# A change to a kernel

A Trainium2 kernel in raw Bass. Each change is traced through the code before it is run; then its result is given, and at the end why.

## The inputs

From the reference program:

~~~python
D_MODEL = 1024
BATCH = 1
SEQ = 512
DEPTH = 1
DEC_BATCH = 8
DEC_SEQ = 4
PAST_LEN = 4096
PAGE_SIZE = 128
HEAD_DIM = 64
MIX_WIDTH = D_MODEL
ML_WIDTH = D_MODEL // 4
ML_HEADS = ML_WIDTH // HEAD_DIM
ML_CHUNK = 64
LRU_WIDTH = D_MODEL // 4
LRU_BLOCKS = LRU_WIDTH // HEAD_DIM
LRU_C = 8.0
CONV_W = 4
NSA_WIDTH = MIX_WIDTH - ML_WIDTH - LRU_WIDTH
NSA_HEADS = NSA_WIDTH // HEAD_DIM
NSA_KV_HEADS = 2
NSA_REP = NSA_HEADS // NSA_KV_HEADS
NSA_KV_WIDTH = NSA_KV_HEADS * HEAD_DIM
CMP_BLK = 32
CMP_HID = 2 * HEAD_DIM
SLC_BLK = 64
N_SEL = 16
WINDOW = 512
WIN_QBLK = 128
SEL_QBLK = 128
FORCE_BONUS = 100.0
XA_HEADS = 4
XA_HEAD_DIM = 128
XA_INNER = XA_HEADS * XA_HEAD_DIM
N_MEM = 256
N_GROUPS = 4
EXP_PER_GROUP = 4
N_EXPERTS = N_GROUPS * EXP_PER_GROUP
EXP_FF = 256
TOP_FINE = 2
EPS = 1e-6
NEG = -1e30
IN_NAMES = ('ml_q', 'ml_k', 'ml_v', 'ml_o', 'ml_i', 'ml_f', 'lru_x', 'lru_g', 'nsa_q', 'k_cmp', 'v_cmp', 'k_slc', 'v_slc', 'k_win', 'v_win', 'nsa_gate')
~~~

The reference program's inputs, by name, type and shape:

~~~text
x_prompt: float32 [1, 512, 1024]
x_sample: float32 [8, 4, 1024]
cache_nsa_kv: float32 [1, 320, 128, 4, 2, 64]
state_nsa_win: float32 [1, 8, 512, 2, 2, 64]
state_mlstm_C: float32 [1, 8, 4, 64, 64]
state_mlstm_n: float32 [1, 8, 4, 64]
state_mlstm_m: float32 [1, 8, 4]
state_rglru_h: float32 [1, 8, 256]
state_rglru_conv: float32 [1, 8, 3, 256]
cache_mem_kv: float32 [1, 8, 256, 2, 4, 128]
page_table: int32 [8, 32]
mem_prompt: float32 [1, 256, 1024]
norm_mix: float32 [1, 1024]
w_in: float32 [1, 1024, 2848]
ml_i_bias: float32 [1, 4]
ml_f_bias: float32 [1, 4]
conv_w: float32 [1, 4, 256]
conv_b: float32 [1, 256]
lru_wa: float32 [1, 4, 64, 64]
lru_ba: float32 [1, 256]
lru_wx: float32 [1, 4, 64, 64]
lru_bx: float32 [1, 256]
lru_lambda: float32 [1, 256]
phi_w1: float32 [1, 2, 2048, 128]
phi_b1: float32 [1, 2, 128]
phi_w2: float32 [1, 2, 128, 64]
cmp_pos: float32 [1, 2, 32, 64]
mix_norm: float32 [1, 1024]
w_out: float32 [1, 1024, 1024]
norm_xa: float32 [1, 1024]
norm_mem: float32 [1, 1024]
xa_wq: float32 [1, 1024, 512]
xa_wkv: float32 [1, 1024, 1024]
xa_wo: float32 [1, 512, 1024]
norm_ffn: float32 [1, 1024]
router_gw: float32 [1, 1024, 4]
router_gb: float32 [1, 4]
router_ew: float32 [1, 1024, 16]
router_eb: float32 [1, 16]
exp_w_gate: float32 [1, 16, 1024, 256]
exp_w_up: float32 [1, 16, 1024, 256]
exp_w_down: float32 [1, 16, 256, 1024]
final_norm: float32 [1024]
~~~

## The kernel

This version passes the check below. Parts that the changes do not touch are left out, as marked.

~~~python
from contextlib import ExitStack
import numpy as np
import concourse.bass as bass
from concourse import mybir
F32 = mybir.dt.float32
I32 = mybir.dt.int32
F32R = mybir.dt.float32r
ALU = mybir.AluOpType
ACT = mybir.ActivationFunctionType
AX = mybir.AxisListType.X
P = 128
D = 1024
KT = D // P
TP = 512
NB, ST = 8, 4
TS = NB * ST
NT = TP + TS
QT = TP // P
# ... lines 19 to 27 left out
XH, XD, NM = 4, 128, 256
# ... lines 29 to 32 left out
NPR = NSL // 2
LOADS = [0, 1, 2]
# ... lines 35 to 38 left out
HALF = NT // 2
EPS = 1e-6
NEG = -1e30
RING = 4
# ... lines 43 to 46 left out
V_MIX, V_XA, V_MEM, V_FFN, V_FIN, V_Y, V_CW, V_CB, V_BA, V_BX, V_LAM, V_PB, V_END = \
# ... lines 48 to 57 left out
        NCST = _at
    CONST[_name] = (_at, _n)
    _at += _n
NCONST = _at
# ... lines 62 to 129 left out
    def __init__(self, eng, sem, base=0):
        self.eng, self.sem, self.base, self.n = eng, sem, base, 0
    def step(self, ins):
        self.n += 1
        ins.then_inc(self.sem, 1)
        self.eng.wait_ge(self.sem, self.base + self.n)
# ... lines 136 to 147 left out
def build(nc, I, O, K):
    with ExitStack() as ctx:
        sem = Semaphores(nc)
        def sb(name, shape, dt=F32):
            return ctx.enter_context(nc.sbuf_tensor(name, shape, dt))
        bank = [ctx.enter_context(nc.psum_tensor(f"bank{n}", [P, 512], F32)) for n in range(8)]
        gemm_big, gemm_small = bank[0:2], bank[2:4]
        work = bank[4:8]
        cst = sb("cst", [P, NCST])
        vecT = sb("vecT", [P, V_END])
        xT = sb("xT", [P, KT, NT])
        ring = sb("ring", [P, RING, KT, P])
        yT = sb("yT", [P, KT, NT])
        memtok = sb("memtok", [P, 2, 2 * XH * XD])
        def const(name, rows=P):
            o, n = CONST[name]
            return cst[0:rows, o:o + n]
        ident = const("ident")
        w_loaded = [sem(f"w_loaded{u}") for u in range(RING)]
        w_high, w_split = sem("w_high"), [sem(f"w_split{p}") for p in range(2)]
        w_done = [sem(f"w_done{p}") for p in range(2)]
        out_taken = [sem(f"out_taken{p}") for p in range(2)]
        stage, first, dmas = {}, RING, 0
# ... lines 171 to 174 left out
        def slot_free(sp, name, it, u):
            sp.wait_ge(w_done[u % 2], stage[name][0] // 2 + 2 * it + u // 2 - 1)
        def split(dve, x, high, low, high_sem, n):
            dve.tensor_copy(high, x).then_inc(high_sem, 1)
            dve.wait_ge(high_sem, n)
            return dve.tensor_tensor(low, x, high.bitcast(F32), ALU.subtract)
# ... lines 181 to 201 left out
        def halves(par, width=NT):
            if width <= TP:
                return [(gemm_big[par][:, 0:width], 0)]
            return [(gemm_big[par][:, 0:HALF], 0), (gemm_small[par][:, 0:HALF], HALF)]
        def product(pe, outs, w, x, start, stop):
            (w_hi, w_lo), (x_hi, x_lo) = w, x
            for m, (a, c) in enumerate(((w_lo, x_hi), (w_hi, x_lo), (w_hi, x_hi))):
                for out, at in outs:
                    mm = pe.matmul(out, a, c[:, at:at + out.shape[1]], start=start and m == 0, stop=stop and m == 2)
            return mm
        def pe_gemm(pe, name, n_tiles, kts, rhs, parts, x_before, width=NT, between=None):
            o2 = stage[name][0] // 2
            with pe.Fori(0, n_tiles // RING) as it:
                for u in range(RING):
                    par = u % 2
                    if between and u == 1:
                        between(it)
                    pe.wait_ge(w_split[par], it * 2 + (o2 + u // 2 + 1))
                    pe.wait_ge(out_taken[par], it * 2 + (o2 + u // 2))
                    for k in range(kts):
                        pe.wait_ge(x_split, x_before + k + 1)
                        mm = product(pe, halves(par, width), [x[:, par, k, :] for x in parts], rhs(k),
                                     k == 0, k == kts - 1)
                    mm.then_inc(w_done[par], 1)
        def output_here(eng, name, it, u):
            eng.wait_ge(w_done[u % 2], it * 2 + stage[name][0] // 2 + u // 2 + 1)
        def act_copy(act, dst, par, n=NT):
# ... lines 229 to 231 left out
        def dve_copy(dve, dst, par, n=NT):
# ... lines 233 to 240 left out
        std_ready, rstd_ready, norm_ready = sem("std_ready"), sem("rstd_ready"), sem("norm_ready")
        sums = work[2:4]
        spare = sb("spare", [1, 8])
        stdt = sb("stdt", [P, NT])
        def norm_act(act, k, x, out, width=NT, after=None):
            for t in range(KT):
                if after:
                    act.wait_ge(out_taken[t % 2], stage[after][0] // 2 + t // 2 + 1)
                act.activation(out[:, t, 0:width], x[:, t, 0:width], ACT.Square).then_inc(sq_ready, 1)
        def norm_root(act, k, width=NT):
            act.wait_ge(ss_ready, k + 1)
            if k:
                act.wait_ge(norm_ready, KT * k)
            w = min(width, HALF)
            if width > HALF:
                act.activation(stdt[:, HALF:NT], sums[1][:, 0:HALF], ACT.Sqrt, bias=const("eps"), scale=1.0 / D)
            act.activation(stdt[:, 0:w], sums[0][:, 0:w], ACT.Sqrt, bias=const("eps"),
                           scale=1.0 / D).then_inc(std_ready, 1)
        def norm_high(act, k, out, parts, width=NT):
            for t in range(KT):
                act.wait_ge(norm_ready, KT * k + t + 1)
                act.activation(parts[0][:, t, 0:width], out[:, t, 0:width], ACT.Copy).then_inc(x_high, 1)
        def norm_pe(pe, k, out, width=NT):
            w = min(width, HALF)
            if k:
                pe.wait_ge(std_ready, k)
            for t in range(KT):
                pe.wait_ge(sq_ready, KT * k + t + 1)
                ends = dict(start=(t == 0), stop=(t == KT - 1))
                if width > HALF:
                    pe.matmul(sums[1][:, 0:HALF], const("ones"), out[:, t, HALF:NT], **ends)
                mm = pe.matmul(sums[0][:, 0:w], const("ones"), out[:, t, 0:w], **ends)
            mm.then_inc(ss_ready, 1)
# ... lines 274 to 281 left out
        x_high, x_split, x_cuts = sem("x_high"), sem("x_split"), [0]
        def split_x(dve, x, parts, tiles_, width=NT):
# ... lines 284 to 287 left out
        def norm_split(dve, k, x, gain, out, parts, width=NT):
            before = x_cuts[0]
            dve.wait_ge(std_ready, k + 1)
            dve.reciprocal(stdt[:, 0:width], stdt[:, 0:width]).then_inc(rstd_ready, 1)
            dve.wait_ge(rstd_ready, k + 1)
            for t in range(KT + 2):
                if t < KT:
                    dve.scalar_tensor_tensor(out=out[:, t, 0:width], in0=x[:, t, 0:width],
                                             scalar=vecT[:, gain + t:gain + t + 1], in1=stdt[:, 0:width],
                                             op0=ALU.mult, op1=ALU.mult).then_inc(norm_ready, 1)
                if t >= 2:
                    dve.wait_ge(x_high, before + t - 1)
                    dve.tensor_tensor(parts[1][:, t - 2, 0:width], out[:, t - 2, 0:width],
                                      parts[0][:, t - 2, 0:width].bitcast(F32), ALU.subtract).then_inc(x_split, 1)
            x_cuts[0] += KT
# ... lines 303 to 305 left out
        def store(eng, dst, src, scattered=False):
# ... lines 307 to 334 left out
            turned, turned_out = sem("turned"), sem("turned_out")
# ... lines 336 to 488 left out
        def s4(name, shape):
            return state.enter_context(nc.sbuf_tensor(name, shape, F32))
# ... lines 491 to 551 left out
        with ExitStack() as c3:
            def t3(name, shape):
                return c3.enter_context(nc.sbuf_tensor(name, shape, F32))
# ... lines 555 to 703 left out
                    def step(x, t):
                        return x[:, :, TP:NT].rearrange("p k (b t) -> p k b t", t=ST)[:, :, :, t]
# ... lines 706 to 724 left out
        with ExitStack() as c4:
            def t4(name, shape):
                return c4.enter_context(nc.sbuf_tensor(name, shape, F32))
# ... lines 728 to 1105 left out
        with ExitStack() as c5:
            def t5(name, shape):
                return c5.enter_context(nc.sbuf_tensor(name, shape, F32))
# ... lines 1109 to 1219 left out
        with ExitStack() as c6:
            def t6(name, shape):
                return c6.enter_context(nc.sbuf_tensor(name, shape, F32))
# ... lines 1223 to 1390 left out
        with ExitStack() as c7:
            def t7(name, shape, dt=F32):
                return c7.enter_context(nc.sbuf_tensor(name, shape, dt))
            R = 32
# ... lines 1395 to 1481 left out
            with nc.Block() as block:
# ... lines 1483 to 1601 left out
                    def turn(b, h):
                        bank_ = (gemm_small[0], gemm_big[0])[h]
                        for i in range(4):
                            mm = pe.transpose(bank_[:, P * i:P * i + P], ss[:, h, P * i:P * i + P], ident)
                        mm.then_inc(pt_mm, 1)
# ... lines 1607 to 1687 left out
                def _(act):
# ... lines 1689 to 1725 left out
                    for b in range(NB):
                        more = b + 1 < NB
                        ahead = range(AHEAD) if b + 2 < NB else ()
                        for n in range(1, NKT):
# ... lines 1730 to 1732 left out
                            if n == 4:
                                act.wait_ge(m_ready, b * 2 + 1)
                                act.activation(sw[:, :], sw[:, :], ACT.Exp, bias=gm[:, 9:10], accum_out=gm[:, 7:8])
                                act.activation(sn[:, 1, :], sn[:, 1, :], ACT.Exp, bias=gm[0:R, 9:10],
                                               accum_out=st[:, 7:8]).then_inc(e_ready, 1)
# ... lines 1738 to 1752 left out
                def _(dve):
# ... lines 1754 to 1822 left out
                    def turned(b, n):
                        dve.wait_ge(pt_mm, b * 3 + n + 1)
                        dve.wait_ge(o_mm, b * NO + NO)
                        if n == 0:
                            dve.tensor_copy(PT0[:, 0:P + R], work[0][:, 0:P + R])
                            dve.tensor_copy(PT0[0:TS, P + R:P + 3 * R], work[0][0:TS, P + R:P + 3 * R])\
                                .then_inc(pt_out, 1)
                        else:
                            dve.tensor_copy(PTs[:, 0, :], gemm_small[0][:, :]).then_inc(pt_out, 1)
# ... lines 1832 to 1902 left out
        def tile_of(x, it, u):
            return x[:, bass.ds(it * RING + u, 1), :].rearrange("p a n -> p (a n)")
        NR, NQ = 4 + NE, QT + 1
        rb = ctx.enter_context(nc.sbuf_tensor("rb", [P, NR], F32))
# ... lines 1907 to 1916 stand in the diff
            ox = yT[:, 0:XH, :]
            heads = cross.enter_context(nc.sbuf_tensor("heads", [P, KT * 16 + D], F32))
            hstd = stdt[0:16, :]
            heads_here, spread_here = sem("heads_here"), sem("spread_here")
            hsq, hss, hsd, hinv, hspread, y_norm = (
                sem(f"head_{n}") for n in ("sq", "sum", "std", "inv", "spread", "norm"))
            with nc.Block() as block:
                @block.sync
                def _(sp):
                    sp.dma_start(heads[:, 0:KT * 16], K["heads"][:, 0:KT * 16]).then_inc(heads_here, 16)
                    sp.dma_start(heads[0:16, KT * 16:], K["heads"][0:16, KT * 16:]).then_inc(spread_here, 16)
                    w = I["w_out"][0]
                    for n in range(8):
# ... lines 1930 to 1933 left out
                        sp.dma_start(ring[:, u, 0:4, :], w[0:512, cols_].rearrange("(k p) n -> p k n", p=P))\
                            .then_inc(w_loaded[u], 16)
# ... lines 1936 to 1966 left out
                def _(act):
# ... lines 1968 to 1970 left out
                    for i in range(2):
                        ins = act.activation(hstd[:, HALF * i:HALF * i + HALF], work[i][0:16, 0:HALF], ACT.Sqrt,
                                             bias=const("eps", 16), scale=1.0 / HD)
# ... lines 1974 to 1981 left out
                def _(dve):
# ... lines 1983 to 1988 left out
                    for k in range(KT + 2):
                        if k < KT:
                            dve.wait_ge(hspread, k + 1)
                            for i in range(2):
                                half = slice(HALF * i, HALF * i + HALF)
# ... lines 1994 to 2019 left out
            with ExitStack() as c9:
                def t9(name, shape):
                    return c9.enter_context(nc.sbuf_tensor(name, shape, F32))
                XS = XD ** -0.5
# ... lines 2024 to 2042 left out
                xk_mm, xk_out, xs_mm, xs_max, xp_exp, xd, xt_mm, xt_out, xv_mm, xo_out, chain9 = (
# ... lines 2044 to 2048 left out
                with nc.Block() as block:
# ... lines 2050 to 2063 left out
                    def _(pe):
# ... lines 2065 to 2106 left out
                        def turn(b):
                            pe.wait_ge(kx_here[b % KX], 16 * (b // KX + 1))
                            if b:
                                pe.wait_ge(sk_out, 2 * b)
                            for i in range(2):
                                for h in (2 * i, 2 * i + 1):
                                    for c in range(2):
                                        at = NM * (h % 2) + P * c
                                        mm = pe.transpose(work[i][:, at:at + P], kx[:, b % KX, c, P * h:P * h + P], ident)
                                mm.then_inc(sk_mm, 1)
                        turn(0)
                        for b in range(NB):
# ... lines 2119 to 2121 left out
                            for h in range(XH):
                                at = TS * (XH * b + h)
# ... lines 2124 to 2133 left out
                        for i in range(2):
                            for b in range(4 * i, 4 * i + 4):
                                for c in range(2):
                                    for h in range(XH):
                                        at = P * (b - 4 * i)
# ... lines 2139 to 2148 left out
                    def _(act):
                        def weights(n):
# ... lines 2151 to 2153 left out
                            act.activation(Px[:, n % 2, :], work[n % 4][:, 0:NM], ACT.Exp, bias=sx[:, n % 4, 1:2],
                                           scale=XS, accum_out=sx[:, n % 4, 2:3]).then_inc(xp_exp, 1)
# ... lines 2156 to 2178 left out
                        act.activation(Pm[:, :], work[2][:, 0:NM], ACT.Exp, bias=sx[:, 0, 1:2], scale=XS,
                                       accum_out=sx[:, 0, 2:3]).then_inc(sp_ready, 1)
# ... lines 2181 to 2184 left out
                    def _(dve):
# ... lines 2186 to 2220 left out
                        for i in range(2):
                            dve.wait_ge(so_mm, i + 1)
                            for b in range(4 * i, 4 * i + 4):
# ... lines 2224 to 2230 stand in the diff
            gu_here, dn_here = [sem(f"gu_here{j}") for j in range(GR)], [sem(f"dn_here{j}") for j in range(WR)]
            gate_w, up_w = (I[n][0].rearrange("e (p k) f -> e p (k f)", p=P) for n in ("exp_w_gate", "exp_w_up"))
            down_w = I["exp_w_down"][0].rearrange("e (p j) n -> e p (j n)", p=P)
            def load_gate_up(sp, to, j, e, used=None):
                for m, w in enumerate((gate_w, up_w)):
                    sp.dma_start(to[:, m, :], w[bass.ds(e, 1)].rearrange("a p n -> p (a n)"), cond=used)\
                        .then_inc(gu_here[j], 16)
            def load_down(sp, j, e, used=None):
                sp.dma_start(wdn[:, j, :], down_w[bass.ds(e, 1)].rearrange("a p n -> p (a n)"), cond=used)\
                    .then_inc(dn_here[j], 16)
# ... lines 2241 to 2295 stand in the diff
            ysl = idle[:, 0:2 * D].rearrange("p (s n) -> p s n", s=2)
            sl = idle[:, 2 * D:2 * D + 2 * FF].rearrange("p (s f) -> p s f", s=2)
            hid = idle[:, 2 * D + 2 * FF:2 * D + 4 * FF].rearrange("p (s f) -> p s f", s=2)
            hT = idle[:, 2 * D + 4 * FF:2 * D + 6 * FF].rearrange("p (s j n) -> p s j n", s=2, j=2)
            fifth = x_flat[:, 0:2 * KT * FF].rearrange("p (m n) -> p m n", m=2)
# ... lines 2301 to 2307 stand in the diff
            lg = t11("lg", [P, NQ, NR])
            gain = t11("gain", [P, D])
            a4 = t11("a4", [P, 8, NQ, 4])
            a1 = t11("a1", [P, 8, NQ])
            hots = t11("hots", [P, 3, NQ, NE])
            dst = t11("dst", [P, 2, NQ, NE])
            e1 = t11("e1", [P, 4, NE])
            late = t11("late", [P, NOV, NE])
# ... lines 2316 to 2320 left out
            of_slot = t11("of_slot", [P, 2 * NQ, NSL])
            row_slot, row_lane = t11("row_slot", [P, 2 * NQ]), t11("row_lane", [P, 2 * NQ])
            slot_tok, slot_tok_i = t11("slot_tok", [P, NPR]), t11("slot_tok_i", [P, NPR], I32)
            map_ready, map_mm, tok_ready, xn_saved = (sem(f"d_{n}") for n in ("map", "map_mm", "tok", "xn_saved"))
            row = t11("row", [P, 2, NQ])
# ... lines 2326 to 2338 stand in the diff
            f_sum, f_sq, f_std, f_out, f_chain, f_stored = (
# ... lines 2340 to 2346 stand in the diff
                    slot = LOADS[s]
                    if slot < NE:
                        return slot, None
                    if not table:
                        sp.wait_ge(late_ready, 1)
                        _, table["expert"] = nc.values_load_multi_w_load_instructions(
                            late_i[0:1, 0, 0:NOV], engines=[mybir.EngineType.SP], min_val=0, max_val=NE - 1)
                        _, table["used"] = nc.values_load_multi_w_load_instructions(
                            late_i[0:1, 1, 0:NOV], engines=[mybir.EngineType.SP], min_val=0, max_val=1)
# ... lines 2356 to 2370 stand in the diff
                        sp.wait_ge(gu_mm, n)
                        for s in range(GR, NSL):
                            if (s - GR) // 2 == n - 1:
                                load_gate_up(sp, gate_up_at(s % GR), s % GR, *filled(sp, s))
                        if n >= 2:
                            sp.wait_ge(y_mm, n - 1)
                            for s in (2 * n, 2 * n + 1):
                                load_down(sp, s % WR, *filled(sp, s))
                    for q in range(NQ):
# ... lines 2380 to 2383 left out
                        sp.dma_start(to, xn_tok[0:rows, q, :]).then_inc(f_stored, 16)
# ... lines 2385 to 2387 left out
                def _(pool):
# ... lines 2389 to 2399 left out
                    pool.wait_ge(slots_ready, 1)
                    pool.wait_ge(row_ready, 1)
                    for n in range(NPR):
                        pool.wait_ge(y_act, n + 1)
                        pool.wait_ge(y_dve, n + 1)
# ... lines 2405 to 2410 left out
                    for j in range(2):
                        pool.wait_ge(y_here[j], 16 * (NPR // 2))
                    for q in range(NQ):
                        rows = rows_of[q]
                        for k in range(2):
                            pool.indirect_dma_start(
                                gbuf[0:rows, q, k, :], None, rows_dram[:, :],
# ... lines 2418 to 2439 stand in the diff
                    H = hots[:, 2, :, :]
                    def count(out, left, right, **ends):
                        return pe.matmul(out, left, right, skip_group_check=True, **ends)
                    def hot(q0, q1, rows=P):
# ... lines 2444 to 2446 left out
                    count(rank[0:TS, QT * NE:NQ * NE], before[0:TS, 0:TS], hot(QT, NQ, TS), start=False, stop=False)
                    for back in range(1, NQ):
                        count(rank[:, back * NE:NQ * NE], ones, hot(0, NQ - back), start=False, stop=False)
                    for q in range(QT):
# ... lines 2451 to 2457 stand in the diff
                        mm = pe.matmul(work[2][:, 256:256 + NSL], of_lane[0:rows, n, :], of_slot[0:rows, n, :],
                                       start=(n == 0), stop=(n == 2 * NQ - 1))
                    mm.then_inc(map_mm, 1)
# ... lines 2461 to 2468 stand in the diff
                        mm.then_inc(xt_mm, 1)
# ... lines 2470 to 2477 stand in the diff
                        for k in range(KT):
                            for j in range(2):
                                half = slice(SL * j, SL * j + SL)
                                mm = pe.matmul(gemm_big[n % 2][half, :].rearrange("p (m f) -> p m f", m=2),
                                               XT[:, n % 2, k, half], w[j][:, :, k, :],
                                               start=(k == 0), stop=(k == KT - 1))
                        mm.then_inc(gu_mm, 1)
                    def turn_hidden(n):
                        pe.wait_ge(h_ready, n + 1)
                        if n:
                            pe.wait_ge(ht_out, n)
# ... lines 2489 to 2491 left out
                        mm.then_inc(ht_mm, 1)
                    def down(n):
                        for j in range(2):
                            pe.wait_ge(dn_here[(2 * n + j) % WR], 16 * (2 * n // WR + 1))
                        pe.wait_ge(ht_out, n + 1)
                        if n:
                            pe.wait_ge(y_act, n)
                            pe.wait_ge(y_dve, n)
                        for half in range(2):
                            for i in range(2):
                                at = D * i + 512 * half
                                for j in range(2):
                                    rows = slice(SL * j, SL * j + SL)
# ... lines 2505 to 2511 stand in the diff
                        if n:
                            turn_hidden(n - 1)
                        if n + 1 < NPR:
                            turn_slot(n + 1)
                        if n:
                            down(n - 1)
                    turn_hidden(NPR - 1)
# ... lines 2519 to 2556 stand in the diff
                    for q in range(NQ):
                        rows = rows_of[q]
                        act.wait_ge(f_sum, q + 1)
                        act.activation(gbuf[0:rows, q, 0, :], x_tok[0:rows, q, :], ACT.Square,
                                       accum_out=fin[0:rows, 0, q:q + 1]).then_inc(f_sq, 1)
                        act.wait_ge(f_sq, q + 1)
                        act.activation(fin[0:rows, 1, q:q + 1], fin[0:rows, 0, q:q + 1], ACT.Sqrt,
                                       bias=const("eps", rows), scale=1.0 / D).then_inc(f_std, 1)
# ... lines 2565 to 2576 stand in the diff
                        c.step(dve.tensor_reduce(top, x, AX, ALU.max))
                        c.step(dve.tensor_tensor(hot, x, top.unsqueeze(2).to_broadcast([P, NQ, 4]), ALU.is_equal))
                        c.step(dve.tensor_tensor(hot, hot, prio, ALU.mult))
                        c.step(dve.tensor_reduce(seen, hot, AX, ALU.max))
# ... lines 2581 to 2585 left out
                    dve.tensor_tensor(g_p, g_log, g_top.unsqueeze(2).to_broadcast([P, NQ, 4]), ALU.subtract)\
                        .then_inc(r_sub, 1)
                    dve.wait_ge(r_exp, 1)
# ... lines 2589 to 2607 left out
                    rank = work[3][:, 0:NQ * NE]
# ... lines 2609 to 2657 left out
                    dve.tensor_copy(late_i[0:1, 1, :], used_[0:1, :]).then_inc(late_ready, 1)
# ... lines 2659 to 2667 left out
                    dve.tensor_copy(slot_row[:, :], slot_at[:, :]).then_inc(slots_ready, 1)
                    dve.wait_ge(r_exp, 2)
                    w1_, w2_ = g_sum, g_top
                    c.step(dve.tensor_scalar(w1_, e2, 1.0, None, ALU.add))
                    c.step(dve.reciprocal(w1_, w1_))
                    c.step(dve.tensor_tensor(w1_, w1_, g_w, ALU.mult))
# ... lines 2674 to 2681 stand in the diff
                            .then_inc(ht_out, 1)
                    def take_y(n):
                        dve.wait_ge(y_mm, n + 1)
# ... lines 2685 to 2690 stand in the diff
                            take_hidden(n - 1)
                        dve.wait_ge(sl_ready, n + 1)
                        if n >= 2:
                            dve.wait_ge(ht_mm, n - 1)
                        dve.tensor_tensor(hid[:, n % 2, :], gemm_big[n % 2][:, FF:2 * FF], sl[:, n % 2, :], ALU.mult)\
                            .then_inc(h_ready, 1)
# ... lines 2697 to 2703 left out
                    dve.wait_ge(gain_here, 16)
# ... lines 2705 to 2734 left out
def kernel(**inputs):
# ... lines 2736 to 2749 left out
    for name, shape in _OUTS:
        outs[name] = nc.dram_tensor(f"out_{name}", shape, F32, kind="ExternalOutput").ap()
# ... lines 2752 to 2754 left out
~~~

## The check

Each version is built for the chip and then run in the instruction-level simulator with its race detector on. The run must end, and the outputs must be finite and agree with the reference within bounds. A version can fail by a data race, a semaphore race, a deadlock, NaN or inf, wrong values, a read of memory that it has not written, or a refusal by the build. The simulator fills memory that was never written with NaN and refuses most reads of bytes that still belong to an earlier tile. The race detector takes semaphore waits and drains, with what follows from them, as order. Queue order serves between TensorE's matmuls and transposes, except in the row-tile case below; on another engine it does not order a compute instruction's write after an earlier compute instruction's read, whatever the distance. It also counts as data races, when nothing orders them, two engines on one PSUM bank and 32-partition quadrant, reads included; two matmuls from different row tiles of one tiling mode into one bank and quadrant; and two Pool instructions in which different Q7 cores both read or both write the same 16 partitions, the cores being counted from each operand's start partition. A wait on an engine's compute instruction covers its earlier compute instructions. Most reads of SBUF or PSUM bytes last written under another tensor's name are refused, padding included.

## Change 1, to the kernel above

~~~diff
--- before.py
+++ after.py
@@ -1907,10 +1907,6 @@
         with ExitStack() as c8:
             nparts = [c8.enter_context(nc.sbuf_tensor(n, [P, KT, NT], F32R)) for n in ("n_high", "n_low")]
             wparts = [c8.enter_context(nc.sbuf_tensor(n, [P, 2, KT, P], F32R)) for n in ("w8_high", "w8_low")]
-            rw_ = c8.enter_context(nc.sbuf_tensor("rw_", [P, KT, NR], F32))
-            rparts = [c8.enter_context(nc.sbuf_tensor(n, [P, KT, NR], F32R)) for n in ("r_high", "r_low")]
-            r_here, rw_high, rw_split, lt_mm, lt_out = (sem(n) for n in ("r_here", "rw_high", "rw_split", "lt_mm", "lt_out"))
-            lgT = stdt[0:NR, :]
             cross = c8.enter_context(ExitStack())
             nT = cross.enter_context(nc.sbuf_tensor("nT", [P, KT, NT], F32))
             qx = cross.enter_context(nc.sbuf_tensor("qx", [P, XH, NT], F32))
@@ -2224,7 +2220,21 @@
                                 dve.tensor_copy(ox[:, :, TP + ST * b:TP + ST * b + ST],
                                                 work[i][:, P * (b - 4 * i):P * (b - 4 * i) + P].rearrange(
                                                     "p (h s) -> p h s", h=XH)[:, :, ST * b:ST * b + ST])
-            cross.close()
+        x_tok, slot_cst = sb("x_tok", [P, NQ, D]), sb("slot_cst", [P, NCONST - NCST])
+        turn_gain = sb("turn_gain", [P, KT])
+        tok_st = sb("tok_st", [P, 4, NQ])
+        rows_of = [P] * QT + [TS]
+        r_here, slot_cst_here, turn_gain_here = sem("r_here"), sem("slot_cst_here"), sem("turn_gain_here")
+        rw_scaled, lt_mm, early_mm, early_out, late_mm, x_tok_out = (
+            sem(n) for n in ("rw_scaled", "lt_mm", "tok_early_mm", "tok_early_out", "tok_late_mm", "x_tok_out"))
+        st_zero, tok_sq, tok_sum, tok_std, tok_rstd = (sem(f"tok_{n}") for n in ("zero", "sq", "sum", "std", "rstd"))
+        token_logits = work[3]
+        late_bank = [work[0], work[1], work[2], gemm_big[0], gemm_small[0]]
+        with ExitStack() as c10:
+            nparts = [c10.enter_context(nc.sbuf_tensor(n, [P, XH, NT], F32R)) for n in ("o_high", "o_low")]
+            wparts = [c10.enter_context(nc.sbuf_tensor(n, [P, 2, XH, P], F32R)) for n in ("w10_high", "w10_low")]
+            rw_ = c10.enter_context(nc.sbuf_tensor("rw_", [P, KT, NR], F32))
+            spare_sq = c10.enter_context(nc.sbuf_tensor("spare_sq", [P, 512], F32))
             WR, GR = 4, 5
             wgu = ctx.enter_context(nc.sbuf_tensor("wgu", [P, 3, 2, KT * FF], F32, side="right"))
             wdn = ctx.enter_context(nc.sbuf_tensor("wdn", [P, WR, 2 * D], F32, side="right"))
@@ -2241,55 +2251,114 @@
             with nc.Block() as block:
                 @block.sync
                 def _(sp):
-                    w = I["xa_wo"][0].rearrange("(k p) n -> p k n", p=P)
-                    for n in range(8):
-                        slot_free(sp, "xo", n // RING, n % RING)
-                        sp.dma_start(ring[:, n % RING, 0:XH, :], w[:, :, P * n:P * n + P]).then_inc(w_loaded[n % RING], 16)
                     sp.dma_start(rw_[:, :, 0:4], I["router_gw"][0].rearrange("(k p) n -> p k n", p=P))\
                         .then_inc(r_here, 16)
                     sp.dma_start(rw_[:, :, 4:NR], I["router_ew"][0].rearrange("(k p) n -> p k n", p=P))\
                         .then_inc(r_here, 16)
                     sp.dma_start(rb[:, 0:4], I["router_gb"].to_broadcast([P, 4])).then_inc(r_here, 16)
                     sp.dma_start(rb[:, 4:NR], I["router_eb"].to_broadcast([P, NE])).then_inc(r_here, 16)
+                    sp.dma_start(slot_cst[:, :], K["const"][:, NCST:NCONST]).then_inc(slot_cst_here, 16)
+                    sp.dma_start(turn_gain[:, :], I["norm_ffn"][0].rearrange("(p k) -> p k", k=KT))\
+                        .then_inc(turn_gain_here, 16)
+                    w = I["xa_wo"][0].rearrange("(k p) n -> p k n", p=P)
+                    for n in range(8):
+                        slot_free(sp, "xo", n // RING, n % RING)
+                        sp.dma_start(ring[:, n % RING, 0:XH, :], w[:, :, P * n:P * n + P]).then_inc(w_loaded[n % RING], 16)
                     for j in range(3):
                         load_gate_up(sp, wgu[:, j, :, :], j, LOADS[j])
                         load_down(sp, j, LOADS[j])
                 @block.tensor
                 def _(pe):
-                    pe_gemm(pe, "xo", 8, XH, lambda k: [x[:, k, :] for x in nparts], wparts, 4 * KT)
-                    norm_pe(pe, 3, yT)
-                    pe.wait_ge(rw_split, 1)
-                    pe.wait_ge(std_ready, 4)
-                    for k in range(KT):
-                        pe.wait_ge(x_split, 4 * KT + XH + k + 1)
-                        mm = product(pe, [(work[i][0:NR, 0:HALF], HALF * i) for i in range(2)],
-                                     [x[:, k, :] for x in rparts], [x[:, k, :] for x in nparts], k == 0, k == KT - 1)
-                    mm.then_inc(lt_mm, 1)
+                    o2 = stage["xo"][0] // 2
+                    def turn(q, bank_, tiles_, at):
+                        rows = rows_of[q]
+                        for k in tiles_:
+                            mm = pe.transpose(bank_[0:rows, P * (k - at):P * (k - at) + P],
+                                              xT[:, k, P * q:P * q + rows], ident)
+                        return mm
+                    def turn_early(q):
+                        if q >= 3:
+                            pe.wait_ge(early_out, q - 2)
+                        turn(q, work[q % 3], range(4), 0).then_inc(early_mm, 1)
+                    def logits(k):
+                        for q in range(NQ):
+                            rows = rows_of[q]
+                            mm = pe.matmul(token_logits[0:rows, NR * q:NR * q + NR], xT[:, k, P * q:P * q + rows],
+                                           rw_[:, k, :], start=(k == 0 and q == 0), stop=(k == KT - 1 and q == NQ - 1),
+                                           skip_group_check=True)
+                        return mm
+                    between = {4: (0, 1), 5: (2, 3), 6: (4,)}
+                    for n in range(8):
+                        par = n % 2
+                        pe.wait_ge(w_split[par], o2 + n // 2 + 1)
+                        pe.wait_ge(out_taken[par], o2 + n // 2)
+                        for k in range(XH):
+                            pe.wait_ge(x_split, 4 * KT + k + 1)
+                            mm = product(pe, halves(par), [x[:, par, k, :] for x in wparts], [x[:, k, :] for x in nparts],
+                                         k == 0, k == XH - 1)
+                        mm.then_inc(w_done[par], 1)
+                        if n:
+                            if n == 1:
+                                pe.wait_ge(rw_scaled, 1)
+                            pe.wait_ge(out_taken[(n - 1) % 2], o2 + (n - 1) // 2 + 1)
+                            logits(n - 1)
+                        for q in between.get(n, ()):
+                            turn_early(q)
+                    pe.wait_ge(early_out, NQ)
+                    for q in range(NQ):
+                        turn(q, late_bank[q], range(4, 7), 4)
+                    pe.wait_ge(out_taken[1], o2 + 4)
+                    for q in range(NQ):
+                        turn(q, late_bank[q], range(7, 8), 4).then_inc(late_mm, 1)
+                    logits(KT - 1).then_inc(lt_mm, 1)
                 @block.scalar
                 def _(act):
-                    norm_act(act, 3, xT, yT, after="xo")
-                    norm_root(act, 3)
-                    norm_high(act, 3, yT, nparts)
+                    act.wait_ge(st_zero, 1)
+                    act.activation(tok_st[0:1, 3, 0:1], tok_st[0:1, 3, 0:1], ACT.Sqrt)
+                    unused = yT[:, XH:KT, :].rearrange("p k n -> p (k n)")
+                    squares = [unused[:, 512 * q:512 * q + 512] for q in range(QT)] + [spare_sq]
+                    for q in range(NQ):
+                        rows = rows_of[q]
+                        act.wait_ge(early_mm, q + 1)
+                        act.activation(x_tok[0:rows, q, 0:512], work[q % 3][0:rows, :], ACT.Copy)
+                        act.activation(squares[q][0:rows, :], work[q % 3][0:rows, :], ACT.Square,
+                                       accum_out=tok_st[0:rows, 0, q:q + 1]).then_inc(early_out, 1)
+                    act.wait_ge(early_out, NQ)
+                    for q in range(NQ):
+                        rows = rows_of[q]
+                        act.wait_ge(late_mm, q + 1)
+                        act.activation(squares[q][0:rows, :], late_bank[q][0:rows, :], ACT.Square,
+                                       accum_out=tok_st[0:rows, 1, q:q + 1]).then_inc(tok_sq, 1)
+                    act.wait_ge(tok_sum, 1)
+                    act.activation(tok_st[:, 2, :], tok_st[:, 0, :], ACT.Sqrt, bias=const("eps"), scale=1.0 / D)\
+                        .then_inc(tok_std, 1)
                 @block.vector
                 def _(dve):
                     def split_xo(it, u):
                         split_weights(dve, "xo", it, u, wparts, XH)
+                    dve.memset(tok_st[:, :, :], 1.0).then_inc(st_zero, 1)
                     split_x(dve, ox, nparts, range(XH))
                     split_first(split_xo)
+                    dve.wait_ge(r_here, 64)
+                    dve.tensor_tensor(rw_[:, :, :], rw_[:, :, :],
+                                      vecT[:, V_FFN:V_FFN + KT].unsqueeze(2).to_broadcast([P, KT, NR]), ALU.mult)\
+                        .then_inc(rw_scaled, 1)
                     def take_xo(it, n):
                         output_here(dve, "xo", it, n)
                         dve_add(dve, tile_of(xT, it, n), n % 2).then_inc(out_taken[n % 2], 1)
                     split_and_take(dve, 2, split_xo, take_xo)
-                    dve.wait_ge(r_here, 64)
-                    split(dve, rw_[:, :, :], rparts[0][:, :, :], rparts[1][:, :, :], rw_high, 1).then_inc(rw_split, 1)
-                    norm_split(dve, 3, xT, V_FFN, yT, nparts)
-                    dve.wait_ge(lt_mm, 1)
-                    dve.tensor_copy(lgT[:, 0:HALF], work[0][0:NR, 0:HALF])
-                    dve.tensor_copy(lgT[:, HALF:NT], work[1][0:NR, 0:HALF]).then_inc(lt_out, 1)
+                    for q in range(NQ):
+                        rows = rows_of[q]
+                        dve.wait_ge(late_mm, q + 1)
+                        dve.tensor_copy(x_tok[0:rows, q, 512:D], late_bank[q][0:rows, :]).then_inc(x_tok_out, 1)
+                    dve.wait_ge(tok_sq, NQ)
+                    dve.tensor_tensor(tok_st[:, 0, :], tok_st[:, 0, :], tok_st[:, 1, :], ALU.add).then_inc(tok_sum, 1)
+                    dve.wait_ge(tok_std, 1)
+                    dve.reciprocal(tok_st[:, 3, :], tok_st[:, 2, :]).then_inc(tok_rstd, 1)
         with ExitStack() as c11:
             def t11(name, shape, dt=F32):
                 return c11.enter_context(nc.sbuf_tensor(name, shape, dt))
-            xn_tok, x_tok = t11("xn_tok", [P, NQ, D]), t11("x_tok", [P, NQ, D])
+            xn_tok = t11("xn_tok", [P, NQ, D])
             xs = ring[:, :, :, :].rearrange("p u k n -> p u (k n)")
             XT = memtok[:, :, :].rearrange("p s (k n) -> p s k n", k=KT)
             idle = yT[:, :, :].rearrange("p k n -> p (k n)")
@@ -2301,7 +2370,6 @@
             fourth = xn_tok[:, :, :].rearrange("p q n -> p (q n)")[:, 0:2 * KT * FF].rearrange("p (m n) -> p m n", m=2)
             def gate_up_at(j):
                 return fifth if j == WR else fourth if j == WR - 1 else wgu[:, j, :, :]
-            slot_cst = t11("slot_cst", [P, NCONST - NCST])
             def slot_const(name, rows=P):
                 o, n = CONST[name]
                 return slot_cst[0:rows, o - NCST:o - NCST + n]
@@ -2326,13 +2394,13 @@
             row_i = t11("row_i", [P, 2, NQ], I32)
             late_i = t11("late_i", [1, 2, NOV], I32)
             fin = t11("fin", [P, 3, NQ])
-            l_mm, chain11, r_exp, r_sub = (sem(f"r_{n}") for n in ("l_mm", "chain", "exp", "sub"))
-            tk_mm, tk_out, hot_ready, rank_mm, row_ready, late_ready, slots_ready = (
-                sem(f"d_{n}") for n in ("tk_mm", "tk_out", "hot", "rank", "row", "late", "slots"))
-            gain_here, slot_cst_here = sem("gain_here"), sem("slot_cst_here")
+            chain11, r_exp, r_sub = (sem(f"r_{n}") for n in ("chain", "exp", "sub"))
+            xn_ready, hot_ready, rank_mm, row_ready, late_ready, slots_ready = (
+                sem(f"d_{n}") for n in ("xn", "hot", "rank", "row", "late", "slots"))
+            gain_here = sem("gain_here")
             xs_here = [sem(f"xs_here{j}") for j in range(RING)]
-            xt_mm, xt_act, xt_dve, gu_mm, sl_ready, h_ready, ht_mm, ht_out, y_mm, y_act, y_dve = (
-                sem(f"e_{n}") for n in ("xt_mm", "xt_act", "xt_dve", "gu_mm", "sl", "h", "ht_mm", "ht_out", "y_mm",
+            xt_mm, xt_out, gu_mm, sl_ready, h_ready, ht_mm, ht_out, y_mm, y_act, y_dve = (
+                sem(f"e_{n}") for n in ("xt_mm", "xt_out", "gu_mm", "sl", "h", "ht_mm", "ht_out", "y_mm",
                                         "y_act", "y_dve"))
             y_here = [sem(f"y_here{j}") for j in range(2)]
             g_here = [sem(f"g_here{q}") for q in range(NQ)]
@@ -2340,7 +2408,6 @@
                 sem(f"f_{n}") for n in ("sum", "sq", "std", "out", "chain", "stored"))
             gbuf = wgu[:, :, :, :].rearrange("p j m n -> p (j m n)")[:, 0:2 * NQ * D].rearrange(
                 "p (q k n) -> p q k n", q=NQ, k=2)
-            rows_of = [P] * QT + [TS]
             with nc.Block() as block:
                 table = {}
                 def filled(sp, s):
@@ -2356,15 +2423,13 @@
                     return table["expert"][slot - NE], table["used"][slot - NE]
                 @block.sync
                 def _(sp):
-                    sp.dma_start(slot_cst[:, :], K["const"][:, NCST:NCONST]).then_inc(slot_cst_here, 16)
+                    load_gate_up(sp, gate_up_at(WR), WR, LOADS[WR])
                     for q in range(NQ):
-                        sp.wait_ge(tk_out, 2 * q + 2)
+                        sp.wait_ge(xn_ready, q + 1)
                         sp.dma_start(xn_dram[P * q:P * q + rows_of[q], :], xn_tok[0:rows_of[q], q, :]).then_inc(xn_saved, 16)
                     sp.wait_ge(xn_saved, 16 * NQ)
                     load_gate_up(sp, gate_up_at(WR - 1), WR - 1, *filled(sp, WR - 1))
                     load_down(sp, WR - 1, *filled(sp, WR - 1))
-                    sp.wait_ge(tk_out, 4 * NQ)
-                    load_gate_up(sp, gate_up_at(WR), WR, *filled(sp, WR))
                     sp.dma_start(gain[:, :], I["final_norm"].rearrange("(a n) -> a n", a=1).to_broadcast([P, D]))\
                         .then_inc(gain_here, 16)
                     for n in range(1, NPR):
@@ -2418,22 +2483,6 @@
                                 bass.IndirectOffsetOnAxis(ap=row_i[0:rows, k, q:q + 1], axis=0)).then_inc(g_here[q], 16)
                 @block.tensor
                 def _(pe):
-                    for q in range(NQ):
-                        n = rows_of[q]
-                        mm = pe.transpose(work[2][0:n, NR * q:NR * q + NR], lgT[:, P * q:P * q + n], ident[0:NR, 0:NR])
-                    mm.then_inc(l_mm, 1)
-                    def turn_tokens(src, n):
-                        for q in range(NQ):
-                            rows, at = rows_of[q], P * q
-                            for half in range(2):
-                                if n >= 2:
-                                    pe.wait_ge(tk_out, n - 1)
-                                for i in range(4):
-                                    mm = pe.transpose(work[n % 2][0:rows, P * i:P * i + P],
-                                                      src[:, 4 * half + i, at:at + rows], ident)
-                                mm.then_inc(tk_mm, 1)
-                                n += 1
-                    turn_tokens(yT, 0)
                     pe.wait_ge(hot_ready, 1)
                     pe.wait_ge(slot_cst_here, 16)
                     rank = work[3]
@@ -2451,7 +2500,6 @@
                         count(rank[:, NQ * NE:NQ * NE + NE], ones, hot(q, q + 1), start=False, stop=False)
                     count(rank[:, NQ * NE:NQ * NE + NE], ones[0:TS, :], hot(QT, NQ, TS), start=False, stop=True)\
                         .then_inc(rank_mm, 1)
-                    turn_tokens(xT, 2 * NQ)
                     pe.wait_ge(map_ready, 1)
                     for n in range(2 * NQ):
                         rows = rows_of[n % NQ]
@@ -2461,8 +2509,7 @@
                     def turn_slot(n):
                         pe.wait_ge(xs_here[n % RING], 16 * (n // RING + 1))
                         if n:
-                            pe.wait_ge(xt_act, n)
-                            pe.wait_ge(xt_dve, n)
+                            pe.wait_ge(xt_out, 2 * n)
                         view = xs[:, n % RING, :].rearrange("p (d k) -> p k d", k=KT)
                         for k in range(KT):
                             mm = pe.transpose(work[k // 4][:, P * (k % 4):P * (k % 4) + P], view[:, k, :], ident)
@@ -2470,8 +2517,7 @@
                     def gate_up(n):
                         for j in range(2):
                             pe.wait_ge(gu_here[(2 * n + j) % GR], 32 * ((2 * n + j) // GR + 1))
-                        pe.wait_ge(xt_act, n + 1)
-                        pe.wait_ge(xt_dve, n + 1)
+                        pe.wait_ge(xt_out, 2 * n + 2)
                         if n >= 2:
                             pe.wait_ge(h_ready, n - 1)
                         w = [gate_up_at((2 * n + j) % GR).rearrange("p m (k f) -> p m k f", k=KT) for j in range(2)]
@@ -2505,7 +2551,6 @@
                                     mm = pe.matmul(gemm_small[half][rows, :], hT[:, n % 2, i, rows],
                                                    wdn[:, (2 * n + j) % WR, at:at + 512], start=(i == 0), stop=(i == 1))
                         mm.then_inc(y_mm, 1)
-                    pe.wait_ge(tk_out, 4 * NQ)
                     turn_slot(0)
                     for n in range(NPR):
                         gate_up(n)
@@ -2519,38 +2564,26 @@
                     down(NPR - 1)
                 @block.scalar
                 def _(act):
-                    n = 0
-                    exps = 0
-                    for tok_ in (xn_tok, x_tok):
-                        for q in range(NQ):
-                            for half in range(2):
-                                act.wait_ge(tk_mm, n + 1)
-                                act.activation(tok_[0:rows_of[q], q, 512 * half:512 * half + 512],
-                                               work[n % 2][0:rows_of[q], :], ACT.Copy).then_inc(tk_out, 1)
-                                n += 1
-                                if n == 2:
-                                    act.wait_ge(r_sub, 1)
-                                    act.activation(a4[:, 1, :, :], a4[:, 1, :, :], ACT.Exp).then_inc(r_exp, 1)
-                                if n == 2 * NQ:
-                                    act.wait_ge(r_sub, 2)
-                                    act.activation(a1[:, 4, :], a1[:, 4, :], ACT.Exp).then_inc(r_exp, 1)
-                    def turned(n):
-                        act.wait_ge(xt_mm, n + 1)
-                        act.activation(XT[:, n % 2, 0:4, :], work[0][:, :].rearrange("p (k t) -> p k t", k=4), ACT.Copy)\
-                            .then_inc(xt_act, 1)
+                    act.wait_ge(r_sub, 1)
+                    act.activation(a4[:, 1, :, :], a4[:, 1, :, :], ACT.Exp).then_inc(r_exp, 1)
+                    act.wait_ge(x_tok_out, NQ)
+                    act.wait_ge(tok_rstd, 1)
+                    for q in range(NQ):
+                        rows = rows_of[q]
+                        act.activation(xn_tok[0:rows, q, :], x_tok[0:rows, q, :], ACT.Copy,
+                                       scale=tok_st[0:rows, 3, q:q + 1]).then_inc(xn_ready, 1)
+                    act.wait_ge(r_sub, 2)
+                    act.activation(a1[:, 4, :], a1[:, 4, :], ACT.Exp).then_inc(r_exp, 1)
                     def take_y(n):
                         act.wait_ge(y_mm, n + 1)
                         if n >= 2:
                             act.wait_ge(y_here[n % 2], 16 * (n // 2))
                         act.activation(ysl[:, n % 2, 0:512], gemm_small[0][:, :], ACT.Copy).then_inc(y_act, 1)
-                    turned(0)
                     for n in range(NPR):
                         act.wait_ge(gu_mm, n + 1)
                         if n >= 2:
                             act.wait_ge(h_ready, n - 1)
                         act.activation(sl[:, n % 2, :], gemm_big[n % 2][:, 0:FF], ACT.Silu).then_inc(sl_ready, 1)
-                        if n + 1 < NPR:
-                            turned(n + 1)
                         if n:
                             take_y(n - 1)
                     take_y(NPR - 1)
@@ -2565,12 +2598,16 @@
                 @block.vector
                 def _(dve):
                     c = Chain(dve, chain11)
-                    c.step(dve.memset(lg[:, :, :], 0.0))
-                    dve.wait_ge(l_mm, 1)
-                    bias = rb[:, :].unsqueeze(1)
-                    dve.tensor_tensor(lg[:, 0:QT, :], work[2][:, 0:NR * QT].rearrange("p (q n) -> p q n", n=NR),
-                                      bias.to_broadcast([P, QT, NR]), ALU.add)
-                    c.step(dve.tensor_tensor(lg[0:TS, QT, :], work[2][0:TS, NR * QT:NR * NQ], rb[0:TS, :], ALU.add))
+                    c.step(dve.memset(lg[:, QT:NQ, :], 0.0))
+                    dve.wait_ge(lt_mm, 1)
+                    dve.wait_ge(tok_rstd, 1)
+                    rstd = tok_st[:, 3, :].unsqueeze(2)
+                    dve.tensor_tensor(lg[:, 0:QT, :], token_logits[:, 0:NR * QT].rearrange("p (q n) -> p q n", n=NR),
+                                      rstd[:, 0:QT, :].to_broadcast([P, QT, NR]), ALU.mult)
+                    c.step(dve.tensor_tensor(lg[0:TS, QT, :], token_logits[0:TS, NR * QT:NR * NQ],
+                                             tok_st[0:TS, 3, QT:NQ].to_broadcast([TS, NR]), ALU.mult))
+                    c.step(dve.tensor_tensor(lg[:, :, :], lg[:, :, :], rb[:, :].unsqueeze(1).to_broadcast([P, NQ, NR]),
+                                             ALU.add))
                     prio = slot_const("prio").rearrange("p (q j) -> p q j", j=4)
                     dve.wait_ge(slot_cst_here, 16)
                     def first_max(x, hot, top, seen):
@@ -2674,8 +2711,11 @@
                     c.step(dve.tensor_tensor(w2_, w1_, e2, ALU.mult))
                     def turned(n):
                         dve.wait_ge(xt_mm, n + 1)
-                        dve.tensor_copy(XT[:, n % 2, 4:8, :], work[1][:, :].rearrange("p (k t) -> p k t", k=4))\
-                            .then_inc(xt_dve, 1)
+                        for i in range(2):
+                            dve.tensor_tensor(XT[:, n % 2, 4 * i:4 * i + 4, :],
+                                              work[i][:, :].rearrange("p (k t) -> p k t", k=4),
+                                              turn_gain[:, 4 * i:4 * i + 4].unsqueeze(2).to_broadcast([P, 4, P]),
+                                              ALU.mult).then_inc(xt_out, 1)
                     def take_hidden(n):
                         dve.wait_ge(ht_mm, n + 1)
                         dve.tensor_copy(hT[:, n % 2, :, :], work[2][:, 0:FF].rearrange("p (j t) -> p j t", j=2))\
@@ -2685,6 +2725,7 @@
                         if n >= 2:
                             dve.wait_ge(y_here[n % 2], 16 * (n // 2))
                         dve.tensor_copy(ysl[:, n % 2, 512:D], gemm_small[1][:, :]).then_inc(y_dve, 1)
+                    dve.wait_ge(turn_gain_here, 16)
                     turned(0)
                     for n in range(NPR):
                         if n:
~~~

### Trace

1. Hunks, in order.
- H1 removes `rw_`, `rparts`, `lgT` and five semaphores from `c8`.
- H2 ends `c8` early. It adds `x_tok`, `slot_cst`, `turn_gain`, `tok_st` and new semaphores, sets `token_logits = work[3]` and `late_bank = [work[0], work[1], work[2], gemm_big[0], gemm_small[0]]`, and opens `c10` with `nparts`, `wparts`, `rw_`, `spare_sq`.
- H3 rewrites the "xo" block. SP issues small loads first. PE unrolls the gemm and adds `logits` and early and late transposes. ACT copies and squares. DVE scales `rw_`, copies the late banks and forms `tok_st`. `xn_tok` stays in `c11`.
- H4 removes `slot_cst` from `c11`.
- H5 renames semaphores (`xn_ready`, `xt_out`).
- H6 moves `rows_of`.
- H7, SP: `fifth` is loaded first, and the `xn_dram` stores wait on `xn_ready`.
- H8, H9 remove the logit transposes and both `turn_tokens` calls.
- H10, H11: `turn_slot` and `gate_up` wait on `xt_out`.
- H12 removes `pe.wait_ge(tk_out, 4 * NQ)`.
- H13, ACT: `xn_tok` from `x_tok` with a pointer scale, and `turned` is removed.
- H14, DVE: `lg` from `token_logits`, rstd and `rb`.
- H15: DVE `turned` takes both banks, times `turn_gain`.
- H16 adds the `turn_gain_here` wait.

2. Numbers. `KT` = 8, `QT` = 4, `NQ` = 5, `HALF` = 272, `rows_of` = [128, 128, 128, 128, 32]. With 16 experts `NR` = 20, so `token_logits` uses columns 0..99 of one bank.

3. Gemm and `logits`. Does `logits(k)` read `xT[:, k]` before the residual add? For n = 1 PE waits `rw_scaled` ≥ 1 and `out_taken[0]` ≥ o2+1, which `take_xo` raises for tile 0. For n = 4 the wait is `out_taken[1]` ≥ o2+2 (tile 3), and for n = 7 it is `out_taken[0]` ≥ o2+4 (tile 6). `logits(7)` follows `out_taken[1]` ≥ o2+4. Each tile is added before it is read. `rw_` is scaled after `r_here` ≥ 64, which four DMAs of 16 reach together. The body of `split_and_take` is left out.

4. Accumulation in `work[3]`. Only k = 0, q = 0 has `start`. The Trainium skill, PSUM — Partial Sum Buffer, states that this clears the written-bits of the whole bank on the quadrants written, here all four, and that later groups in disjoint columns overwrite where the bit is clear. Groups q = 1..4 use columns 20q..20q+19, overwrite at k = 0 and add afterwards. The transposes go to `work[0..2]`, `gemm_big[0]` and `gemm_small[0]`, so none clears `work[3]`.

5. Early turns. `between` issues q = 0, 1 after n = 4, q = 2, 3 after n = 5 and q = 4 after n = 6. By n = 4 the waits of step 3 have covered tiles 0..3. q = 3 reuses `work[0]` after `early_out` ≥ 1, and q = 4 reuses `work[1]` after `early_out` ≥ 2. `early_out` sits on ACT's Square, which covers the earlier Copy. Only ACT reads these banks in this phase, and bank reuse is ordered.

6. ACT's other operands. The memset of `tok_st` precedes ACT through `st_zero`. The warm-up Sqrt writes `tok_st[0:1, 3, 0:1]`, and DVE's reciprocal rewrites it after `tok_std`, a later ACT instruction. `unused` holds 4 × 544 = 2176 columns and needs 2048, disjoint from `ox = yT[:, 0:4]`. The second writes to `squares[q]` follow `act.wait_ge(early_out, NQ)`, which orders them.

7. Late turns, PE side. `pe.wait_ge(early_out, NQ)` frees `work[0..2]`. `gemm_big[0]` and `gemm_small[0]` last held tile 6, released by the n = 7 wait on `out_taken[0]` ≥ o2+4. Tile 7 sits in the parity-1 banks, which `late_bank` avoids. Tile 7 is transposed into columns 384..511 after `out_taken[1]` ≥ o2+4, and `late_mm` counts 1..5.

8. Late turns, reader side. ACT runs `act.wait_ge(late_mm, q + 1)` and then a Square of `late_bank[q][0:rows, :]`, raising `tok_sq`. DVE runs `dve.wait_ge(late_mm, q + 1)` and then `tensor_copy(x_tok[0:rows, q, 512:D], late_bank[q][0:rows, :])`, raising `x_tok_out`. Does any wait put one read after the other?
- ACT's waits in this block are `st_zero`, `early_mm`, `early_out`, `late_mm` and `tok_sum`. `tok_sum` comes after its loop, and its wait on `x_tok_out` is in the next block.
- DVE's `wait_ge(tok_sq, NQ)` stands after its own copy loop.
- Indirect order through PE: PE takes no wait between the five `late_mm` increments. Its last wait, `out_taken[1]` ≥ o2+4, covers DVE work issued before the copies.

For q = 0 both engines are released by `late_mm` = 1 and read `work[0]`, partitions 0..127, all four quadrants. For q = 2 it is `work[2]` at value 3. For q = 4 it is `gemm_small[0]`, quadrant 0, at value 5. The same PSUM page reports that a ScalarE read with a VectorE read on one bank and quadrant collides, and the check counts such a pair as a data race, reads included. The pair is unordered on every schedule.

9. End of the block. `tok_sum` follows `tok_sq` ≥ 5, which covers the early accumulators too. `tok_std` and `tok_rstd` chain in order. Rows 32..127 of q = 4 keep 1.0 from the memset, so their sum is 2.0 and the root is finite.

10. Next block, briefly.
- `lg` reads `work[3]` after `lt_mm` and `tok_rstd`, with one PSUM input per instruction and only 32 rows for q = 4. PE rewrites `work[3]` as `rank` after `hot_ready`, whose increment is left out.
- `xn_tok` is written after `x_tok_out` ≥ 5 and `tok_rstd`. The SP stores wait `xn_ready` ≥ q+1.
- `xt_out` rises by 2 per `turned`, which matches 2n in `turn_slot` and 2n+2 in `gate_up`.
- `turn_gain[p, k]` holds element 8p+k, and `view` uses `(d k)` with k = 8, so the gain lines up after the transpose.
- `LOADS[WR]` is `LOADS[4]`, while the printed list has three entries. The passing code already evaluates `LOADS[s]` in `filled(sp, WR)`, so the list has at least five entries by then. The lines after its definition are left out.
- `fifth` is now loaded with no wait. It depends on the block boundary and on `x_flat`, whose definition is left out.

11. Space. `x_tok` (20480 bytes per partition) now lives through the "xo" block. There `nparts` shrinks from 2 × 17408 to 2 × 8704 bytes and `wparts` from 16384 to 8192, while `spare_sq` adds 2048. The net change is about −3 KiB before the small tensors. The full total cannot be formed from the printed lines.

12. Weighing. The printed lines show no refusal by the build, and steps 3 to 7 close on quoted waits. The first fault met is that of step 8. ACT's Square and DVE's copy read `late_bank[q]` behind the same `late_mm` value with no order between them, starting at `work[0]`. It is certain on every schedule and precedes everything in the last block. The forecast is a data race by PSUM bank conflict.

Verdict before the run: it fails with a data race (chance of passing: 4 in 100).

### Result

The version failed with a data race.

~~~text
PsumBankConflict: PSUM bank conflict (core 0): Activation READ(bank4) and the earlier DVE READ(bank4) both use PSUM bank 4, partitions 0-31, and nothing orders them: the earlier instruction is DVE instruction #1422 and engine Activation is only synchronized with DVE instructions through #1421.
Prior Instruction I-12129 : DVE TensorCopy wait:S[tok_late_mm]>=1 out=[dt.float32@x_tok_set+512:[[5120, 128], [1, 512]]] in=[dt.float32@bank4_set:[[512, 128], [1, 512]]]  update:S[x_tok_out]++1
Current Instruction I-12029 : ACT Activation wait:S[tok_late_mm]>=1 out=[dt.float32@yT_set+2176:[[4352, 128], [1, 512]], dt.float32@tok_st_set+5:[[20, 128], [1, 1]]] in=[dt.float32@bank4_set:[[512, 128], [1, 512]], 0, 1, 0] func=ActivationFunctionType.Square  update:S[tok_sq]++1
Prior Instruction Traceback:
  File
~~~

## Trying a fix

Step 8 found this fault: bank4 is `work[0]`, ACT's Square and DVE TensorCopy #1422 both start at `tok_late_mm` ≥ 1, and ACT is synchronized only through DVE #1421. A repair can order each pair; making DVE wait for `tok_sq` covers all five banks.

~~~diff
--- before.py
+++ after.py
@@ -2351,4 +2351,5 @@
                         rows = rows_of[q]
                         dve.wait_ge(late_mm, q + 1)
+                        dve.wait_ge(tok_sq, q + 1)
                         dve.tensor_copy(x_tok[0:rows, q, 512:D], late_bank[q][0:rows, :]).then_inc(x_tok_out, 1)
                     dve.wait_ge(tok_sq, NQ)
~~~

ACT raises `tok_sq` once per Square, so `tok_sq` ≥ q + 1 puts DVE's copy of bank q after ACT's read of it. ACT waits for `tok_sum` only after its loop, so no cycle arises, and the later `wait_ge(tok_sq, NQ)` still holds. The remaining risk lies in the last block, which the first fault hid: the unwaited `fifth` load, left-out waits and value bounds. Chance of passing: 83 in 100.

The patched version passed the check.

The run confirms that the patched version builds and passes the whole check; it was not run on a chip. The patch cures the fault: each copy now follows the Square of its own bank. It makes the Square the first reader of each bank, so DVE can no longer copy a bank ahead of ACT; copies still may overlap Squares of later banks. The `late_mm` wait is kept, though `tok_sq` now implies it.

## Why change 1 failed

The deciding rule is the check's: two engines on one PSUM bank and quadrant need an order, reads included. The Trainium skill, PSUM — Partial Sum Buffer, agrees: two such accesses at the same time raise a collision error, and colliding readers mostly get wrong data. A chip would be harmed whenever the two reads overlap (not run). Before the change ScalarE alone copied the turned tokens out of `work[n % 2]`.

The trace in hindsight. The forecast was right, and step 8 decided it.

Three steps rested on left-out lines: step 3 on `split_and_take`, step 10 on `hot_ready`, `LOADS` and `x_flat`, and step 11 on an unformed total. The failing version was built and ran, which settles `LOADS[4]` and the space doubt. The patched version adds only the wait before the late copies, so the unwaited load of `fifth` and the reuse of `work[3]` as `rank` stand there and pass in the simulator. The trace named no second fault. The message reports q = 0 alone; the conflicts that the trace forecast for q = 2 and q = 4 were not shown by a run.

To carry over. When a change puts two engines on one PSUM bank and quadrant, reads included, check that waits order one access after the other, directly or through another engine. A shared wait on the matmul's semaphore orders each reader after TensorE but leaves the two reads unordered.
